# A change to a kernel

A Trainium2 kernel in Tile. Each change is traced through the code before it is run; then its result is given, and at the end why.

## The reference

~~~python
import jax, jax.numpy as jnp
from jax import lax
import numpy as np
D_MODEL = 1024
BATCH = 1
SEQ = 512
DEPTH = 1
N_Q_HEADS = 16
N_KV_HEADS = 2
HEAD_DIM = 64
Q_PER_KV = N_Q_HEADS // N_KV_HEADS
WINDOW = 128
BLOCK = 128
ROPE_THETA = 500000.0
ROPE_DIM = HEAD_DIM // 4
ATTN_W = N_Q_HEADS * HEAD_DIM
KV_W = N_KV_HEADS * HEAD_DIM
CONV_CH = D_MODEL
CONV_WIDTH = 31
D_FF = 2816
PLE_DIM = 256
EPS = 1e-6
NEG_INF = -1e30
SPLIT_SIZES = (ATTN_W, KV_W, KV_W, 2 * CONV_CH, 2 * D_MODEL)
D_IN = sum(SPLIT_SIZES)
kernel_name = "hybrid_swa_sink_conformer_conv_macaron_ple"
def rmsnorm(x, g):
    xf = x.astype(jnp.float32)
    y = xf * lax.rsqrt(jnp.mean(xf * xf, axis=-1, keepdims=True) + EPS) * g.astype(jnp.float32)
    return y.astype(x.dtype)
def layernorm(x, g, b):
    xf = x.astype(jnp.float32)
    mu = jnp.mean(xf, axis=-1, keepdims=True)
    xc = xf - mu
    var = jnp.mean(xc * xc, axis=-1, keepdims=True)
    y = xc * lax.rsqrt(var + EPS) * g.astype(jnp.float32) + b.astype(jnp.float32)
    return y.astype(x.dtype)
def swiglu(h, w_gu, w_down):
    g, u = jnp.split(h @ w_gu, 2, axis=-1)
    return (jax.nn.silu(g) * u) @ w_down
def partial_rope(t, cos, sin):
    half = ROPE_DIM // 2
    t1 = t[..., :half]
    t2 = t[..., half:ROPE_DIM]
    rot = jnp.concatenate([t1 * cos - t2 * sin, t2 * cos + t1 * sin], axis=-1)
    return jnp.concatenate([rot.astype(t.dtype), t[..., ROPE_DIM:]], axis=-1)
def rope_tables(seq):
    inv_freq = ROPE_THETA ** (-jnp.arange(0, ROPE_DIM, 2, dtype=jnp.float32) / ROPE_DIM)
    ang = jnp.arange(seq, dtype=jnp.float32)[:, None] * inv_freq[None, :]
    return jnp.cos(ang)[None, :, None, :], jnp.sin(ang)[None, :, None, :]
def sliding_window_attention(q, k, v, sinks):
    B, S = q.shape[0], q.shape[1]
    nb = S // BLOCK
    qb = q.reshape(B, nb, BLOCK, N_KV_HEADS, Q_PER_KV, HEAD_DIM)
    def band(t):
        tb = t.reshape(B, nb, BLOCK, N_KV_HEADS, HEAD_DIM)
        prev = jnp.concatenate([jnp.zeros_like(tb[:, :1]), tb[:, :-1]], axis=1)
        return jnp.concatenate([prev, tb], axis=2)
    kb, vb = band(k), band(v)
    scale = HEAD_DIM ** -0.5
    s = jnp.einsum('bnqhgd,bnkhd->bnhgqk', qb, kb,
                   preferred_element_type=jnp.float32) * scale
    qi = jnp.arange(BLOCK)[:, None]
    kj = jnp.arange(2 * BLOCK)[None, :]
    delta = qi + BLOCK - kj
    kpos = jnp.arange(nb)[:, None, None] * BLOCK + kj[None] - BLOCK
    valid = (delta >= 0) & (delta < WINDOW) & (kpos >= 0)
    s = jnp.where(valid[None, :, None, None], s, NEG_INF)
    sink = sinks.astype(jnp.float32).reshape(N_KV_HEADS, Q_PER_KV)[None, None, :, :, None, None]
    m = jnp.maximum(jnp.max(s, axis=-1, keepdims=True), sink)
    pr = jnp.exp(s - m)
    denom = jnp.sum(pr, axis=-1, keepdims=True) + jnp.exp(sink - m)
    o = jnp.einsum('bnhgqk,bnkhd->bnqhgd', pr / denom, vb.astype(jnp.float32))
    return o.reshape(B, S, ATTN_W).astype(q.dtype)
def causal_depthwise_conv(u, w_dw, b_dw):
    up = jnp.pad(u, ((0, 0), (CONV_WIDTH - 1, 0), (0, 0)))
    y = lax.conv_general_dilated(up, w_dw[:, None, :], window_strides=(1,), padding='VALID',
                                 dimension_numbers=('NWC', 'WIO', 'NWC'),
                                 feature_group_count=CONV_CH)
    return y + b_dw
def setup_inputs(seed: int = 0) -> dict:
    key = jax.random.key(seed)
    ks = jax.random.split(key, 32)
    def nrm(k, shape, scale):
        return jax.random.normal(k, shape, jnp.float32) * scale
    def gain(k, shape):
        return 1.0 + 0.05 * jax.random.normal(k, shape, jnp.float32)
    L = DEPTH
    return {
        "x": nrm(ks[0], (BATCH, SEQ, D_MODEL), 1.0),
        "p": nrm(ks[1], (DEPTH, BATCH, SEQ, PLE_DIM), 1.0),
        "ffn1_norm": gain(ks[2], (L, D_MODEL)),
        "ffn1_wgu": nrm(ks[3], (L, D_MODEL, 2 * D_FF), D_MODEL ** -0.5),
        "ffn1_wdown": nrm(ks[4], (L, D_FF, D_MODEL), D_FF ** -0.5),
        "mix_norm": gain(ks[5], (L, D_MODEL)),
        "w_in": nrm(ks[6], (L, D_MODEL, D_IN), D_MODEL ** -0.5),
        "q_norm": gain(ks[7], (L, HEAD_DIM)),
        "k_norm": gain(ks[8], (L, HEAD_DIM)),
        "sinks": nrm(ks[9], (L, N_Q_HEADS), 0.5),
        "attn_proj": nrm(ks[10], (L, ATTN_W, D_MODEL), ATTN_W ** -0.5),
        "dw_w": nrm(ks[11], (L, CONV_WIDTH, CONV_CH), CONV_WIDTH ** -0.5),
        "dw_b": nrm(ks[12], (L, CONV_CH), 0.02),
        "conv_ln_g": gain(ks[13], (L, CONV_CH)),
        "conv_ln_b": nrm(ks[14], (L, CONV_CH), 0.02),
        "conv_proj": nrm(ks[15], (L, CONV_CH, D_MODEL), CONV_CH ** -0.5),
        "w_out": nrm(ks[16], (L, D_MODEL, D_MODEL), D_MODEL ** -0.5),
        "ffn2_norm": gain(ks[17], (L, D_MODEL)),
        "ffn2_wgu": nrm(ks[18], (L, D_MODEL, 2 * D_FF), D_MODEL ** -0.5),
        "ffn2_wdown": nrm(ks[19], (L, D_FF, D_MODEL), D_FF ** -0.5),
        "ple_proj": nrm(ks[20], (L, PLE_DIM, D_MODEL), PLE_DIM ** -0.5),
        "ple_norm": gain(ks[21], (L, D_MODEL)),
        "ple_gate_norm": gain(ks[22], (L, D_MODEL)),
        "ple_gate_w": nrm(ks[23], (L, D_MODEL, D_MODEL), D_MODEL ** -0.5),
    }
def reference(x, p, ffn1_norm, ffn1_wgu, ffn1_wdown, mix_norm, w_in, q_norm, k_norm, sinks,
              attn_proj, dw_w, dw_b, conv_ln_g, conv_ln_b, conv_proj, w_out,
              ffn2_norm, ffn2_wgu, ffn2_wdown, ple_proj, ple_norm, ple_gate_norm, ple_gate_w):
    B, S = x.shape[0], x.shape[1]
    cos, sin = rope_tables(S)
    offs = np.cumsum((0,) + SPLIT_SIZES)
    for i in range(DEPTH):
        x = x + 0.5 * swiglu(rmsnorm(x, ffn1_norm[i]), ffn1_wgu[i], ffn1_wdown[i])
        h = rmsnorm(x, mix_norm[i])
        z = h @ w_in[i]
        zq, zk, zv, zc, zg = [z[..., offs[j]:offs[j + 1]] for j in range(len(SPLIT_SIZES))]
        q = rmsnorm(zq.reshape(B, S, N_Q_HEADS, HEAD_DIM), q_norm[i])
        k = rmsnorm(zk.reshape(B, S, N_KV_HEADS, HEAD_DIM), k_norm[i])
        v = zv.reshape(B, S, N_KV_HEADS, HEAD_DIM)
        q = partial_rope(q, cos, sin)
        k = partial_rope(k, cos, sin)
        a = sliding_window_attention(q, k, v, sinks[i]) @ attn_proj[i]
        ca, cb = jnp.split(zc, 2, axis=-1)
        u = ca * jax.nn.sigmoid(cb)
        u = causal_depthwise_conv(u, dw_w[i], dw_b[i])
        c = jax.nn.silu(layernorm(u, conv_ln_g[i], conv_ln_b[i])) @ conv_proj[i]
        ga, gb = jnp.split(zg, 2, axis=-1)
        merged = jax.nn.sigmoid(ga) * a + jax.nn.sigmoid(gb) * c
        x = x + merged @ w_out[i]
        x = x + 0.5 * swiglu(rmsnorm(x, ffn2_norm[i]), ffn2_wgu[i], ffn2_wdown[i])
        e = rmsnorm(p[i] @ ple_proj[i], ple_norm[i])
        gate = jax.nn.sigmoid(rmsnorm(x, ple_gate_norm[i]) @ ple_gate_w[i])
        x = x + gate * e
    return x
_drawn_inputs = setup_inputs
def setup_inputs(seed=0):
    import zlib
    import numpy as np
    out = dict(_drawn_inputs(seed))
    spreads = {}
    factors = {'ffn1_norm': 2.785,
     'mix_norm': 2.999,
     'q_norm': 8.0,
     'k_norm': 8.0,
     'sinks': 59.437,
     'dw_b': 4.876,
     'conv_ln_g': 3.26,
     'conv_ln_b': 8.0,
     'ffn2_norm': 3.318,
     'ple_gate_norm': 53.808,
     'ple_norm': 8.0}
    for name, (base, spread) in spreads.items():
        noise = np.random.default_rng([zlib.crc32(name.encode()), seed]).standard_normal(out[name].shape)
        drawn = base * np.exp(spread * noise) if base else spread * noise
        out[name] = __import__('jax').numpy.asarray(drawn.astype(out[name].dtype))
    for name, factor in factors.items():
        out[name] = (out[name] * factor).astype(out[name].dtype)
    return out
~~~

## The kernel

This version passes the check below. Parts that the changes do not touch are left out, as marked.

~~~python
import heapq
from bisect import insort
from collections import deque
from contextlib import contextmanager
import concourse.bass as bass
import concourse.tile as tile
from concourse import mybir
F32 = mybir.dt.float32
F32R = mybir.dt.float32r
I32 = mybir.dt.int32
AF = mybir.ActivationFunctionType
ALU = mybir.AluOpType
AX = mybir.AxisListType
P = 128
S = 512
NT = S // P
D = 1024
KD = D // P
# ... lines 19 to 22 left out
HD = 64
NPAIR = NH // 2
W = 128
TAPS = 31
PAD = TAPS - 1
# ... lines 28 to 30 left out
PIECE = 1024
# ... lines 32 to 47 left out
        self.name, self.shape, self.dtype, self.cls = name, tuple(shape), dtype, cls
        self.log = []
        self.left = 0
        self.after = 0.0
        self.slot = self.real = None
# ... lines 53 to 100 left out
class V:
    def __init__(self, vt, ops=()):
        self.vt, self.ops = vt, ops
# ... lines 104 to 115 left out
    def region(self):
        import numpy as np
        key = (self.vt.shape, repr(self.ops))
        if key not in _REGION:
# ... lines 120 to 140 left out
    def free(self):
# ... lines 142 to 147 left out
class Dram:
    def __init__(self, key, ops=()):
        self.key, self.ops = key, ops
    def __getitem__(self, idx):
        return Dram(self.key, self.ops + (("get", idx),))
# ... lines 153 to 171 left out
        self.name, self.ops, self.started = name, [], False
SETS = {"Exp": "e", "Sigmoid": "s", "Silu": "s"}
class Program:
    def __init__(self):
        self.ops, self.groups, self.tiles = [], [], []
        self.cur = self.behind = None
        for name, eng in (("tensor", "PE"), ("vector", "DVE"), ("scalar", "ACT"), ("gpsimd", "POOL"), ("sync", "SP"), ("flex", "FLEX")):
            setattr(self, name, Engine(self, eng))
    def tile(self, name, shape, dtype, cls):
        vt = VT(name, shape, dtype, cls)
        self.tiles.append(vt)
        return V(vt)
    @contextmanager
    def group(self, name):
        was, self.cur = self.cur, Group(name)
        self.groups.append(self.cur)
        yield
        self.cur = was
    def add(self, eng, what, a, k):
        op = Op()
        op.flex = eng == "FLEX"
        eng = "DVE" if op.flex else eng
        op.i, op.eng, op.home, op.what, op.a, op.k = len(self.ops), eng, eng, what, a, k
# ... lines 195 to 202 left out
        op.preds, op.succs = {}, []
        op.start = op.end = None
        op.done = False
        for vs, w in ((ins, False), (out, True)):
            for v in vs:
                p0, p1, m, _ = v.region()
# ... lines 209 to 221 left out
        op.outs = [v.vt for v in out]
        op.vts = list(dict.fromkeys(v.vt for v in out + ins))
        for vt in op.vts:
            vt.left += 1
        self.costs(op, "POOL" if op.flex else None)
        op.group = None
# ... lines 228 to 238 left out
    def costs(self, op, eng=None):
# ... lines 240 to 243 left out
        eng = eng or op.eng
        op.lock = eng == "POOL"
# ... lines 246 to 282 left out
        elif eng == "POOL" and op.what == "dma_start":
            op.cost, op.lat, op.lock = ADD_ISSUE, 0.0, False
            v = op.writes[0]
            op.dma = v.free() * v.shape[0] * 4 / ADD_RATE
        elif eng == "POOL":
            op.lat = 0.15
            if op.what == "tensor_tensor":
                op.cost = 0.14 + n * 2.1e-3
            elif op.what == "tensor_scalar":
                op.cost = 0.25 + n * 0.8e-3
            else:
                op.cost = 0.12 + n * 1.0e-3
        else:
            op.cost, op.lat = 0.47, 0.0
            v = (op.writes + op.reads)[0]
            op.dma = v.free() * v.shape[0] * 4 / 240e3
class Engine:
    def __init__(self, prog, name):
        self.prog, self.name = prog, name
    def __getattr__(self, what):
        def call(*a, **k):
            self.prog.add(self.name, what, a, k)
        return call
ENGINES = ("PE", "DVE", "ACT", "POOL", "SP")
def deadlines(prog, when):
    end = max(when.values()) + 12.0
    gend = {}
    for g in prog.groups:
        gend[g] = when[g.ops[-1]] + g.ops[-1].cost
    for op in reversed(prog.ops):
        if op.eng == "PE":
            ls = when[op]
        else:
            ls = end
            for v in op.reads:
                if v.vt.cls == "ps" and not v.vt.name.startswith("cz"):
                    for o, w in op.preds.items():
                        if o.eng == "PE" and w:
                            ls = min(ls, gend[o.group] + (LATE if v.vt.late else 5.0))
        for s in op.succs:
            d = s.ls
            if s.preds[op] and not s.eng == op.eng == "PE":
                d -= op.lat + (1.8 + op.dma if op.dma else 0.0)
            ls = min(ls, d - op.cost)
# ... lines 327 to 334 stand in the diff
    free = {c: deque(range(n)) for c, n in slots.items()}
    inuse = dict.fromkeys(CAPS, 0)
    ready = {e: [] for e in ENGINES}
    busy = dict.fromkeys(ENGINES, 0.0)
    hold = dict.fromkeys(ENGINES, 0.0)
    lock_dve = lock_pool = 0.0
    for op in prog.ops:
        op.npred = len(op.preds)
        op.eng = op.home
        op.start = op.end = None
        op.done = False
    for vt in prog.tiles:
        vt.slot = None
        vt.n = vt.left
    for g in prog.groups:
        g.started = False
    pending = list(prog.groups)
# ... lines 352 to 358 left out
    for op in prog.ops:
        if op.npred == 0:
            push(0.0, "ready", op)
        if op.outs and op.outs[0].after:
            push(op.outs[0].after, "wake")
# ... lines 364 to 367 left out
    left = len(prog.ops)
    idle_sp = None
    def can(op, slack):
        for vt in op.outs:
            if vt.slot is None:
                break
# ... lines 374 to 382 left out
        for c, vts in need.items():
# ... lines 384 to 416 left out
        busy[op.eng] = t + c
# ... lines 418 to 484 left out
    while left:
# ... lines 486 to 489 left out
        while events and events[0][0] <= t + 1e-9:
            _, _, kind, x = heapq.heappop(events)
# ... lines 492 to 556 left out
    return max(op.end for op in prog.ops)
def passes(n, part):
    prog = record()
# ... lines 560 to 568 left out
    for _ in range(n):
        deadlines(prog, when)
        spans.append(simulate(prog, SLOTS))
        prog.groups.sort(key=lambda g: g.ops[0].start)
# ... lines 573 to 576 left out
def plan():
    best = None
    for part in (1.0, 0.5, 0.0):
        prog, spans = passes(4, part)
        if best is None or min(spans) < best[0]:
            best = min(spans), part, spans.index(min(spans)) + 1
    prog, spans = passes(best[2], best[1])
    return prog, spans[-1]
SLOTS = {"a": 70, "raw": 4, "hi": 4, "lo": 4, "ps": 8, "k": 2, "x": 8, "c": 100000}
def record():
    nc = Program()
    def ps_tile(name):
        return nc.tile(name, [P, S], F32, "ps")
    def ftile(name):
        return nc.tile(name, [P, S], F32, "a")
    def rtile(name):
        return nc.tile(name, [P, S], F32R, "a")
# ... lines 594 to 606 left out
    def split_into(hi, lo, src, scale=None, eng=nc.vector):
        if scale is None:
            nc.scalar.activation(hi, src, AF.Copy)
            eng.tensor_tensor(lo, src, hi.bitcast(F32), op=ALU.subtract)
        else:
            nc.scalar.activation(hi, src, AF.Copy, scale=scale)
            nc.vector.scalar_tensor_tensor(
                lo, src, scale, hi.bitcast(F32), op0=ALU.mult, op1=ALU.subtract
            )
    def split(name, src, scale=None):
        hi, lo = rtile(f"{name}_h"), rtile(f"{name}_l")
# ... lines 618 to 623 stand in the diff
        for c in range(cuts):
            s = slice(c * n // cuts, (c + 1) * n // cuts)
            d = slice(off + s.start, off + s.stop)
# ... lines 627 to 632 stand in the diff
        nc.tensor.matmul(ps, w[0], x[1], start=False, stop=stop, skip_group_check=skip)
    def part(w, s):
        return w[0][:, s], w[1][:, s]
    def rsqrt(name, v, n, outs, h, b):
        y = small(f"{name}_y", n)
        nc.vector.tensor_single_scalar(
            h.bitcast(I32), v.bitcast(I32), 1, op=ALU.logical_shift_right
        )
# ... lines 641 to 644 left out
        for i in range(3):
            nc.vector.tensor_tensor(b, h, y, op=ALU.mult)
            nc.vector.tensor_tensor(b, b, y, op=ALU.mult)
            for o in outs if i == 2 else [y]:
                nc.vector.scalar_tensor_tensor(o, b, 1.5, y, op0=ALU.add, op1=ALU.mult)
    def colsum(name, accs):
        ps = ps_tile(f"{name}_cs")
        with nc.group(f"{name}_cs"):
            for t in range(NT):
                for i, acc in enumerate(accs):
                    nc.tensor.matmul(
                        ps[:, t : t + 1], acc[:, t * P : (t + 1) * P], ones[:, 0:1],
                        start=i == 0, stop=i == len(accs) - 1,
                    )
        return ps
    def mean_rstd(name, accs, n):
        ps = colsum(name, accs)
        v, r = ps[:, 8 : 8 + NT], ps[:, 16 : 16 + NT]
        nc.vector.tensor_scalar(v, ps[:, 0:NT], 1.0 / n, EPS, op0=ALU.mult, op1=ALU.add)
        rs = small(f"{name}_r", NT)
        rsqrt(name, v, NT, [r, rs], ps[:, 32 : 32 + NT], ps[:, 40 : 40 + NT])
        return r, rs
    def spread(name, rr, raw=False):
        r, rs = rr
        rh = nc.tile(f"{name}_rh", [P, NT], F32R, "c")
        nc.scalar.activation(rh, rs, AF.Copy)
        rl = r.vt_view(24, NT)
        nc.vector.tensor_tensor(rl, r, rh.bitcast(F32), op=ALU.subtract)
        ps = ps_tile(f"{name}_sp")
        dgs = []
        for part, src in (("h", r), ("l", rl)):
# ... lines 676 to 682 left out
            dgs.append(dg.rearrange("p t q -> p (t q)"))
        with nc.group(f"{name}_sp"):
            for i, dg in enumerate(dgs):
                nc.tensor.matmul(ps, ones_r, dg, start=i == 0, stop=i == 1)
        if raw:
            return ps
        rb = ftile(f"{name}_rb")
        nc.scalar.copy(rb, ps)
        return rb
    def wide_rstd(name, acc):
        parts = split(f"{name}_a", acc)
        ps, b = ps_tile(f"{name}_mb"), ps_tile(f"{name}_nb")
        with nc.group(f"{name}_mb"):
            for i, part_ in enumerate(parts):
                nc.tensor.matmul(ps, mean_r, part_, start=i == 0, stop=i == 1)
        y = ftile(f"{name}_rb")
        nc.vector.tensor_scalar(y, ps, 1.0, EPS, op0=ALU.mult, op1=ALU.add)
# ... lines 700 to 702 left out
        for _ in range(3):
# ... lines 704 to 707 left out
    class SumSq:
        def __init__(self, name):
            self.name, self.accs, self.n = name, [], 0
        def add(self, v, on_act=False, accs=1):
            n = self.n
            to = ftile(f"{self.name}_sq{n}")
            if on_act:
                nc.scalar.activation(to, v, AF.Square)
            else:
                nc.gpsimd.tensor_tensor(to, v, v, op=ALU.mult)
            if n < accs:
                self.accs.append(to)
            else:
                acc = self.accs[n % accs]
# ... lines 722 to 727 stand in the diff
            nc.scalar.activation(to, v, AF.Square)
            if n == 1:
                self.run, self.one = ps_tile(f"{self.name}_acc"), to
            else:
                a = self.one if n == 2 else self.run
                nc.vector.tensor_tensor(to if n == last else self.run, a, to, op=ALU.add)
            if n == last:
                self.accs.append(to)
    warm = ps_tile("warm")
    with nc.group("warm"):
        for _ in range(WARM):
            nc.tensor.matmul(warm[:, 0:P], ones, ones, start=True, stop=True)
    g_all = nc.tile("g_all", [P, 8, KD], F32, "c")
    nc.scalar.dma_start(g_all, Dram("gains"))
    g_ffn1, g_mix, g_ffn2, g_gate, g_ple, dwb, lng, lnb = (g_all[:, i] for i in range(8))
    nc.scalar.activation(small("table", 1), ones[:, 0:1], AF.Silu)
    x, h = [], []
    ss = SumSq("n1")
    for k in range(KD):
        x.append(nc.tile(f"x{k}", [P, S], F32, "x"))
        nc.sync.dma_start(x[k], Dram("xT")[k])
        h.append(split(f"h1_{k}", x[k], g_ffn1[:, k : k + 1]))
    acc = ps_tile("n1_acc")
    for k in range(KD):
        sq = ftile(f"n1_sq{k}")
        sq.vt.after = 14.0
        nc.scalar.activation(sq, x[k], AF.Square)
        if k == KD - 1:
            ss.accs.append(sq)
        if k:
            nc.vector.tensor_tensor(sq if k == KD - 1 else acc, acc if k > 1 else last, sq, op=ALU.add)
        last = sq
    masks = nc.tile("masks", [P, W], F32, "c")
    nc.sync.dma_start(masks, Dram("masks"))
    cs = nc.tile("cs", [P, NT, 2, 16], F32, "a")
    nc.sync.dma_start(cs, Dram("cs"))
    gq, gk, sinks = (nc.tile(n, [P, w], F32, c) for n, w, c in (("gq", HD, "a"), ("gk", HD, "a"), ("sinks", NH, "c")))
    nc.sync.dma_start(gq, Dram("gq"))
    nc.sync.dma_start(gk, Dram("gk"))
    nc.sync.dma_start(sinks, Dram("sinks"))
# ... lines 768 to 786 left out
    def sums(tag, gain, rb):
# ... lines 788 to 798 left out
        for q in range(KD // 4):
# ... lines 800 to 807 left out
            for f in range(4):
                hi, lo = split(f"{tag}_t{f}_{q}", vs[f])
# ... lines 810 to 813 left out
    def unit(name, src, n, col, forms, first=None):
        A = {}
        for b, cls in ((11, "raw"), (12, "raw"), (21, "raw"), (22, "k")):
# ... lines 817 to 823 left out
        cuts = [slice(c * half, (c + 1) * half) for c in range(2)]
        zs = [nc.tile(f"zs_{name}_{c}", [P, S], F32, "ps")[:, 0:half] for c in range(2)]
# ... lines 826 to 828 left out
            return [nc.tile(f"w{p}_{name}_{f}", [P, PIECE], F32R, p)[:, 0:n] for p in ("hi", "lo")]
# ... lines 830 to 843 left out
        def times(m, f, w, to, start):
            with nc.group(f"{name}_p{f}_{m}"):
                for k, x_ in enumerate(forms[f]):
                    c = col(k, m)
                    wk = part(w, slice(c, c + P))
# ... lines 849 to 861 left out
    def ffn(tag, wgu, wdown, h, gain, ss, after, cuts, wide, plain, mid=None):
        rb = None
        ws, gu = {}, {}
        def products(i, ks):
            if i not in gu:
                gu[i] = ps_tile(f"{tag}_g{i}"), ps_tile(f"{tag}_u{i}")
            for k in ks:
                if k % 4 == 0:
                    ws[i] = piece(wgu, 2 * i + k // 4, cuts=cuts)
                if k == ks[0]:
                    cm = nc.group(f"{tag}_gu{i}_{k}")
                    cm.__enter__()
                c = (k % 4) * 256
                for j, ps in enumerate(gu[i]):
                    mm3(
                        ps, part(ws[i], slice(c + j * P, c + (j + 1) * P)), h[k], k == 0, k == KD - 1,
                        0 if cuts > 1 and i == k == 0 else 1,
                    )
            cm.__exit__(None, None, None)
        us = {}
        def gated(i):
            pg, pu = gu[i]
# ... lines 884 to 891 left out
        def act_forms(i, u0, u1):
# ... lines 893 to 900 left out
            for n1, n2, v, sign in ((2, 3, u1, -1.0), (5, 6, t1, None), (7, 4, t2, -1.0)):
                hi, lo = split(f"{tag}_f{i}_{n1}", v, sign)
                f[n1], f[n2] = ((hi[:, t], lo[:, t]) for t in (lo_, hi_))
            acts.append(f)
        def pair(i, T, hn):
# ... lines 906 to 912 left out
            for f, m, b1, b2 in at:
# ... lines 914 to 917 left out
                elif f == 6:
                    nc.scalar.copy(v[0][:, hi_], b2)
                    nc.scalar.copy(v[1][:, hi_], b1)
                elif f == 7:
                    nc.vector.tensor_tensor(v[0][:, hi_], b1, v[0][:, hi_], op=ALU.add)
                    nc.vector.tensor_tensor(v[1][:, hi_], b2, v[1][:, hi_], op=ALU.add)
                    if m == 0:
                        nc.scalar.activation(g[0], g[0], AF.Silu)
                        nc.scalar.activation(g[1][:, hi_], g[1][:, hi_], AF.Silu, scale=-1.0)
# ... lines 927 to 929 left out
                elif m == 0:
                    nc.scalar.activation(g[1][:, lo_], b2, AF.Silu, scale=-1.0)
# ... lines 932 to 934 left out
        def down(p0, p1, halves=(0, 1)):
            np = p1 - p0
            forms = {f: [acts[p][f] for p in range(p0, p1)] for f in range(1, 8)}
            for oo in halves:
                def src(b):
                    return Dram(wdown)[((p0 // 4) * 2 + oo) * 4 + 2 * (b // 10 - 1) + b % 10 - 1][:, 0 : 2 * np * P]
                at = unit(f"{wdown}{p0}_{oo}", src, 2 * np * P, lambda k, m: (m * np + k) * P, forms)
# ... lines 942 to 950 left out
        first = None
        for k in range(KD):
            if k == (6 if cuts > 1 else 1):
                rp = spread(f"{tag}_n", mean_rstd(f"{tag}_n", ss.accs, D), True)
                rb = ftile(f"{tag}_n_rb")
                nc.scalar.copy(rb, rp)
            for i in range(2):
                products(i, [k])
# ... lines 959 to 966 stand in the diff
                ps.vt.late = True
            gated(i)
        for i in range(plain, KF, 2):
            pair(i, T, hn)
            for d in DOWNS.get(i, ()):
                down(*d)
            if mid and i == 18:
                mid()
    def next_norm(tag, gain):
# ... lines 976 to 992 stand in the diff
    def conv_gate(c):
        pb = proj(f"cb{c}", "wzc", 2 * c + 1, h2)
        sg = ftile(f"sg{c}")
        nc.vector.tensor_tensor(sg, pb, rb2, op=ALU.mult)
        nc.scalar.activation(sg, sg, AF.Sigmoid)
        nc.gpsimd.tensor_tensor(sg, sg, rb2, op=ALU.mult)
        us[c] = ftile(f"u{c}")
        nc.vector.tensor_tensor(us[c], pas[c], sg, op=ALU.mult)
        conv(c)
    def conv(c):
        u = us[c]
        ys[c] = ftile(f"y{c}")
        ext = c not in POOLCH
        y = nc.tile(f"cz{c}", [P, S], F32, "ps") if ext else ys[c]
# ... lines 1007 to 1009 left out
        for d in [*range(2, TAPS), 1] if ext else range(1, TAPS):
            wk = dww[:, c, PAD - d : TAPS - d]
            yd, ud = y[:, d:S], u[:, 0 : S - d]
            if not ext:
                t = ftile(f"ct{c}_{d}")[:, 0 : S - d]
                nc.scalar.activation(t, ud, AF.Copy, scale=wk)
                nc.gpsimd.tensor_tensor(yd, yd, t, op=ALU.add)
            elif d == 1:
                nc.vector.tensor_copy(ys[c][:, 0:1], y[:, 0:1])
                nc.vector.scalar_tensor_tensor(ys[c][:, d:S], ud, wk, yd, op0=ALU.mult, op1=ALU.add)
            else:
                nc.vector.scalar_tensor_tensor(yd, ud, wk, yd, op0=ALU.mult, op1=ALU.add)
    def heads_rsqrt(tag, zs, n, scale, psum):
        v = small(f"{tag}_v", NT * n)
        for t, z3 in enumerate(zs):
            sq = nc.tile(f"{tag}_sq{t}", [P, n, HD], F32, "a")
            nc.scalar.activation(sq, z3, AF.Square)
            nc.vector.reduce_sum(v[:, t * n : (t + 1) * n], sq, axis=AX.X)
        c = 1.0 / scale**2
        ps = ps_tile(f"{tag}_rs")
        v2 = ps[:, 0 : NT * n]
        nc.vector.tensor_scalar(v2, v, c / HD, c * EPS, op0=ALU.mult, op1=ALU.add)
        r = ps[:, 64 : 64 + NT * n] if psum else small(f"{tag}_r", NT * n)
        rsqrt(tag, v2, NT * n, [r], ps[:, 128 : 128 + NT * n], ps[:, 192 : 192 + NT * n])
        return [r[:, t * n : (t + 1) * n] for t in range(NT)]
    def rope(tag, z3, n, tab, t):
        w = nc.tile(f"{tag}_w", [P, n, 16], F32, "a")
        cos = tab[:, t, 0].unsqueeze(1).broadcast_to([P, n, 16])
        for d in (0, 8):
            sin = tab[:, t, 1, d : d + 8].unsqueeze(1).broadcast_to([P, n, 8])
# ... lines 1040 to 1066 stand in the diff
            z = nc.tile(f"zk{t}", [P, NKV, HD], F32, "a")
            p4 = pss[t].rearrange("p (b d) -> p b d", d=HD)
            r = r2k[:, t : t + 1]
            nc.scalar.activation(z, p4[:, 0:2], AF.Copy, scale=r)
            nc.scalar.activation(vf[:, t], p4[:, 2:4], AF.Copy, scale=r)
            for hh in range(NKV):
                split_into(vp[t][:, hh, hh], vp[t][:, hh, 1 - hh], p4[:, 2 + hh], scale=r)
            k3s.append(z)
        for t in range(NT - 1, 0, -1):
# ... lines 1076 to 1079 left out
        for t, k3 in enumerate(k3s):
            nc.vector.tensor_tensor(k3, k3, rk[t].unsqueeze(2).broadcast_to([P, NKV, HD]), op=ALU.mult)
            rest = k3[:, :, 16:HD]
            nc.gpsimd.tensor_tensor(rest, rest, gqk.unsqueeze(1).broadcast_to([P, NKV, HD - 16]), op=ALU.mult)
            rope(f"k{t}", k3, NKV, kcs, t)
        pt = ps_tile("kTp")
        with nc.group("kT"):
            for t, k3 in enumerate(k3s):
# ... lines 1088 to 1090 left out
    def queries(g):
        pss = token_major(f"q{g}", "wq", 4 * g, 4, 2, S)
        for t in range(NT):
            z = zq[g, t] = ftile(f"zq{g}_{t}")
            nc.scalar.activation(z, pss[t], AF.Copy, scale=r2k[:, t : t + 1])
        z3s = [zq[g, t].rearrange("p (h d) -> p h d", d=HD) for t in range(NT)]
        rq[g] = heads_rsqrt(f"q{g}", z3s, 8, HD**-0.5, False)
        for t in range(NT):
            rope(f"q{g}_{t}", z3s[t], 8, qcs, t)
    state = {}
    later = masks.unsqueeze(1).broadcast_to([P, 2, W])
    def scores(g, t):
        pt = ps_tile(f"qTp{g}_{t}")
        with nc.group(f"qT{g}_{t}"):
            for j in range(4):
                nc.tensor.transpose(pt[:, j * P : (j + 1) * P], zq[g, t][:, j * P : (j + 1) * P], ident)
        qT = split(f"qT{g}_{t}", pt)
        nb = 1 if t == 0 else 2
        t0 = t + 1 - nb
# ... lines 1110 to 1125 stand in the diff
                    nc.vector.tensor_tensor(sj, bs[hh][:, :, 0], later, op=ALU.add)
                else:
                    nc.scalar.copy(sj, bs[hh][:, :, 1])
                    nc.vector.copy_predicated(sj, later.bitcast(I32), bs[hh][:, :, 0])
            mj = m[:, 4 * jp : 4 * jp + 4].rearrange("p (j h) -> p j h", h=2)
            nc.vector.tensor_reduce(mj, s[jp], axis=AX.X, op=ALU.max, negate=True)
        nc.vector.tensor_tensor(m, m, rq[g][t], op=ALU.mult)
        nc.vector.tensor_tensor(m, m, sinks_n[:, 8 * g : 8 * g + 8], op=ALU.min)
        state[g, t] = s, m
    def softmax(g, t):
        s, m = state[g, t]
        es, den = small(f"es{g}_{t}", 8), small(f"den{g}_{t}", 8)
        nc.gpsimd.tensor_tensor(es, sinks[:, 8 * g : 8 * g + 8], m, op=ALU.add)
        nc.scalar.activation(es, es, AF.Exp)
        sis = [s[i // 4][:, i // 2 % 2, i % 2] for i in range(8)]
        for i, si in enumerate(sis):
            v = slice(i, i + 1)
            nc.scalar.activation(si, si, AF.Exp, bias=m[:, v], scale=rq[g][t][:, v], accum_out=den[:, v])
        nc.gpsimd.tensor_tensor(den, den, es, op=ALU.add)
        nc.vector.reciprocal(den, den)
        for i, si in enumerate(sis):
            if i in (6, 7):
                nc.scalar.activation(si, si, AF.Copy, scale=den[:, i : i + 1])
# ... lines 1149 to 1151 left out
    def values(g, t):
        s, _ = state[g, t]
        parts = []
        for hh in range(2):
            pt = ps_tile(f"pT{g}_{t}_{hh}")
            with nc.group(f"pT{g}_{t}_{hh}"):
                for j in range(4):
                    nc.tensor.transpose(pt[:, j * P : (j + 1) * P], s[j // 2][:, j % 2, hh], ident)
            pr = split(f"p{g}_{t}_{hh}", pt)
            if t == 0:
                parts.append((hh, vp[0], pr))
                continue
            parts.append((hh, vp[t - 1], pr))
            po = rtile(f"po{g}_{t}_{hh}h"), rtile(f"po{g}_{t}_{hh}l")
# ... lines 1166 to 1187 left out
    def attn_gate(o):
        pg = proj(f"ga{o}", "wzg", 2 * o, h2)
        sg = sga[o] = ftile(f"sga{o}")
        nc.vector.tensor_tensor(sg, pg, rb2, op=ALU.mult)
# ... lines 1192 to 1205 left out
    def conv_out_gate(o):
        pg = proj(f"gb{o}", "wzg", 2 * o + 1, h2)
        sg = sgb[o] = ftile(f"sgb{o}")
        nc.vector.tensor_tensor(sg, pg, rb2, op=ALU.mult)
        nc.scalar.activation(sg, sg, AF.Sigmoid)
    cv = []
    def conv_norm():
        accs = [ftile("ln_acc0"), ftile("ln_acc1")]
        for p in range(2):
            eng = (nc.gpsimd, nc.vector)[p]
            chans = [c for c in range(KD) if (c in POOLCH) == (p == 0)]
            eng.tensor_tensor(accs[p], ys[chans[0]], ys[chans[1]], op=ALU.add)
            for c in chans[2:]:
                eng.tensor_tensor(accs[p], accs[p], ys[c], op=ALU.add)
        nc.gpsimd.tensor_tensor(accs[0], accs[0], accs[1], op=ALU.add)
        parts = split("ln_s", accs[0])
        mub = ps_tile("ln_mb")
        with nc.group("ln_mb"):
            for i, part_ in enumerate(parts):
                nc.tensor.matmul(mub, mean_r, part_, start=i == 0, stop=i == 1)
        ssl = SumSq("ln_v")
        for c in range(KD):
            nc.vector.tensor_tensor(ys[c], ys[c], mub, op=ALU.subtract)
            ssl.add(ys[c], on_act=True, accs=2)
        rbl = spread("ln_v", mean_rstd("ln_v", ssl.accs, D))
        for c in range(KD):
            nc.vector.tensor_tensor(ys[c], ys[c], rbl, op=ALU.mult)
            nc.scalar.activation(
                ys[c], ys[c], AF.Silu, bias=lnb[:, c : c + 1], scale=lng[:, c : c + 1]
            )
            cv.append(split(f"cv{c}", ys[c]))
    pin, es = [], []
    sse = SumSq("ple")
    def embedding(i):
        if not pin:
            for k in range(KP):
                t = ftile(f"pin{k}")
                nc.sync.dma_start(t, Dram("pT")[k])
                pin.append(split(f"pin{k}", t))
        w = piece("wple", i)
        for j in range(4):
            n = 4 * i + j
            ps = ps_tile(f"e{n}")
            with nc.group(f"e{n}"):
                for k in range(KP):
# ... lines 1251 to 1265 stand in the diff
        "Q": queries,
        "a": conv_in,
        "b": conv_gate,
        "g": attn_gate,
        "p": attn_proj,
        "h": conv_out_gate,
        "L": lambda n: conv_norm(),
        "A": lambda n: scores(n // NT, n % NT),
        "E": lambda n: softmax(n // NT, n % NT),
        "V": lambda n: values(n // NT, n % NT),
# ... lines 1276 to 1279 left out
    for o in range(KD):
        pc = proj(f"cp{o}", "wcp", o, cv)
        nc.vector.tensor_tensor(sgb[o], pc, sgb[o], op=ALU.mult)
        nc.vector.tensor_tensor(mas[o], mas[o], sgb[o], op=ALU.add)
        mg.append(split(f"mg{o}", mas[o]))
    h3, ss3, after = next_norm("f2", g_ffn2)
    for o in range(KD):
        ps = proj(f"wo{o}", "wout", o, mg)
        nc.vector.tensor_tensor(x[o], ps, x[o], op=ALU.add)
        after(o)
# ... lines 1290 to 1297 stand in the diff
        n = S // 2 if o == KD - 1 else S
        for c in range(0, S, n):
            v = slice(c, c + n)
            nc.vector.tensor_tensor(gt[:, v], ps[:, v], rb4[:, v], op=ALU.mult)
            nc.scalar.activation(gt[:, v], gt[:, v], AF.Sigmoid)
            nc.vector.tensor_tensor(gt[:, v], gt[:, v], es[o][:, v], op=ALU.mult)
            nc.vector.tensor_tensor(x[o][:, v], x[o][:, v], gt[:, v], op=ALU.add)
# ... lines 1305 to 1336 stand in the diff
    prog, _ = plan()
    engines = {"PE": nc.tensor, "DVE": nc.vector, "ACT": nc.scalar, "POOL": nc.gpsimd, "SP": nc.sync}
    with (
        tc.tile_pool(name="sb", bufs=1) as sb,
        tc.tile_pool(name="few", bufs=1) as few,
        tc.tile_pool(name="psum", bufs=1, space=bass.MemoryType.PSUM) as psum,
        tc.manual_schedule(),
    ):
        def real(v):
            if isinstance(v, V):
                if v.vt.real is None:
                    pool = psum if v.vt.cls == "ps" else few if v.vt.cls == "c" else sb
                    v.vt.real = pool.tile(
                        list(v.vt.shape), v.vt.dtype, tag=f"{v.vt.cls}{v.vt.slot}", name=v.vt.name, bufs=1
                    )
                return v.real()
            if isinstance(v, Dram):
                return replay(aps[v.key], v.ops)
            return v
        made = {}
        held = turns(prog)
        sync = mybir.DependencyInfo(mybir.DependencyClass.Sync, mybir.DependencyReason.DATA)
        for op in sorted(prog.ops, key=lambda o: (o.start, o.i)):
            a = [real(v) for v in op.a]
            k = {n: real(v) for n, v in op.k.items()}
            made[op] = getattr(engines[op.eng], op.what)(*a, **k)
            if op in held:
                tc.add_manual_dep(made[op].ins, made[held[op]].ins.name, sync, reason="port")
def _layout(inputs):
    import numpy as np
    f = {k: np.asarray(v) for k, v in inputs.items()}
    def feat(v):
        return v.reshape(KD, P).T
# ... lines 1370 to 1372 left out
    def wgu(w):
        v = w.reshape(2, 4, P, 2, KF, P)
        return v.transpose(4, 0, 2, 1, 3, 5).reshape(2 * KF, P, PIECE)
# ... lines 1376 to 1388 left out
    wkv = win[:, o[1] : o[3]].reshape(2, 4, P, 2 * P).transpose(0, 2, 1, 3).reshape(2, P, PIECE)
# ... lines 1390 to 1454 left out
~~~

## The check

Each version is built for the chip and then run in the instruction-level simulator with its race detector on. The run must end, and the outputs must be finite and agree with the reference within bounds. A version can fail by a data race, a semaphore race, a deadlock, NaN or inf, wrong values, a read of memory that it has not written, or a refusal by the build. The simulator fills memory that was never written with NaN and refuses most reads of bytes that still belong to an earlier tile. Tile gives a tile its slot at its first write; tiles of one tag take their slots in the order in which the code first writes them, while other ready work may be reordered; a deadlock over slots is found when the kernel is built.

## Change 1, to the kernel above

~~~diff
--- before.py
+++ after.py
@@ -327,8 +327,13 @@
         if op.outs and op.outs[0].cls in ("hi", "lo"):
             ls -= MARGIN
         op.ls = ls
+SUMMED = dict(wzc=0, wzg=0, wgate=0)
 WINDOW = 10
-PLAIN = 4, 2
+WHOLE = True
+INSB = ()
+DONE = 0, 1, 4, 5, 2, 3, 6, 7
+CUT = 4
+PLAIN = 6, 4
 DOWNS = {8: [(0, 4)], 20: [(4, 8), (8, 11)]}
 SPARE = 0, 1, 3, 6
 def simulate(prog, slots):
@@ -618,6 +623,8 @@
         split_into(hi, lo, src, scale)
         return hi, lo
     def piece(key, i, n=PIECE, off=0, cuts=1):
+        if key in SUMMED and i >= SUMMED[key]:
+            return residue(key, i)
         raw = nc.tile(f"raw_{key}{i}", [P, PIECE], F32, "raw")
         hi = nc.tile(f"whi_{key}{i}", [P, PIECE], F32R, "hi")
         lo = nc.tile(f"wlo_{key}{i}", [P, PIECE], F32R, "lo")
@@ -627,6 +634,15 @@
             nc.sync.dma_start(raw[:, s], Dram(key)[i][:, d])
             split_into(hi[:, s], lo[:, s], raw[:, s], eng=nc.flex if key in FLEX else nc.vector)
         return hi, lo
+    def residue(key, i):
+        raw = nc.tile(f"raw_{key}{i}", [P, PIECE], F32, "raw")
+        hi = nc.tile(f"whi_{key}{i}", [P, PIECE], F32R, "hi")
+        rest = nc.tile(f"wlo_{key}{i}", [P, PIECE], F32R, "lo")
+        nc.sync.dma_start(raw, Dram(key)[i])
+        nc.scalar.activation(rest, raw, AF.Copy, scale=-1.0)
+        nc.scalar.activation(hi, raw, AF.Copy)
+        nc.gpsimd.dma_start(rest, raw, accum_op=ALU.add)
+        return hi, rest
     def mm3(ps, w, x, start, stop, first=1, skip=False):
         nc.tensor.matmul(ps, w[first], x[0], start=start, stop=False, skip_group_check=skip)
         nc.tensor.matmul(ps, w[1 - first], x[0], start=False, stop=False, skip_group_check=skip)
@@ -722,6 +738,14 @@
                 eng = nc.gpsimd if n % accs == 0 else nc.vector
                 eng.tensor_tensor(acc, acc, to, op=ALU.add)
             self.n += 1
+        def in_sbuf(self, v, last):
+            n = self.n = self.n + 1
+            to = ftile(f"{self.name}_sq{n}")
+            nc.scalar.activation(to, v, AF.Square)
+            if n == 1:
+                self.accs.append(to)
+            else:
+                nc.flex.tensor_tensor(self.accs[0], self.accs[0], to, op=ALU.add)
         def in_psum(self, v, last):
             n = self.n = self.n + 1
             to = ftile(f"{self.name}_sq{n}")
@@ -959,8 +983,8 @@
                 first = first or nc.groups[-1].ops[0]
         for i in range(plain):
             if i > 1:
-                products(i, range(4))
-                products(i, range(4, KD))
+                for k in range(0, KD, CUT):
+                    products(i, range(k, k + CUT))
         T, hn = sums(tag, gain, rp)
         for i in range(plain):
             for ps in gu[i]:
@@ -976,17 +1000,30 @@
         h, ss = [None] * KD, SumSq(f"{tag}_ss")
         def after(o):
             h[o] = split(f"{tag}_h{o}", x[o], gain[:, o : o + 1])
-            ss.in_psum(x[o], KD)
+            (ss.in_sbuf if tag in INSB else ss.in_psum)(x[o], KD)
         return h, ss, after
     h2, ss2, after = next_norm("mix", g_mix)
     ffn("f1", "wgu1", "wd1", h, g_ffn1, ss, after, 4, False, PLAIN[0])
-    def proj(tag, key, i, h, nk=KD):
+    def proj(tag, key, i, h, nk=KD, cuts=1):
         w = piece(key, i)
         ps = ps_tile(tag)
-        with nc.group(tag):
-            for k in range(nk):
-                mm3(ps, part(w, slice(k * P, (k + 1) * P)), h[k], k == 0, k == nk - 1)
+        for c in range(cuts):
+            v = slice(c * S // cuts, (c + 1) * S // cuts)
+            with nc.group(f"{tag}_{c}"):
+                for k in range(nk):
+                    mm3(ps[:, v], part(w, slice(k * P, (k + 1) * P)), part(h[k], v), k == 0, k == nk - 1)
         return ps
+    def proj2(tag, key, os, h):
+        out = {}
+        for n in range(2):
+            for o in os:
+                if n == 0:
+                    out[o] = piece(key, o), ps_tile(f"{tag}{o}")
+                w, ps = out[o]
+                with nc.group(f"{tag}{o}_{n}"):
+                    for k in DONE[4 * n : 4 * n + 4]:
+                        mm3(ps, part(w, slice(k * P, (k + 1) * P)), h[k], k == DONE[0], k == DONE[-1])
+        return {o: ps for o, (w, ps) in out.items()}
     us, ys, pas = [None] * KD, [None] * KD, [None] * KD
     def conv_in(c):
         pas[c] = proj(f"ca{c}", "wzc", 2 * c, h2)
@@ -1040,27 +1077,25 @@
             nc.gpsimd.tensor_tensor(w[:, :, d : d + 8], z3[:, :, 8 - d : 16 - d], sin, op=ALU.mult)
         nc.gpsimd.tensor_tensor(z3[:, :, 0:16], z3[:, :, 0:16], cos, op=ALU.mult)
         nc.gpsimd.tensor_tensor(z3[:, :, 0:16], z3[:, :, 0:16], w, op=ALU.add)
-    def token_major(tag, key, i0, n_pieces, kper, n):
+    def token_major(tag, key, i0, n_pieces, kper, n, ks=range(KD)):
         per = S // n
         banks = [ps_tile(f"{tag}b{b}") for b in range(NT // per)]
         pss = [banks[t % len(banks)][:, (t // len(banks)) * n :][:, 0:n] for t in range(NT)]
         ws = [piece(key, i0 + i) for i in range(n_pieces)]
         with nc.group(tag):
-            for t0 in range(0, NT, len(banks)):
-                for i in range(n_pieces):
-                    for kk in range(kper):
-                        k = i * kper + kk
-                        wk = part(ws[i], slice(kk * n, (kk + 1) * n))
-                        for t in range(t0, t0 + len(banks)):
-                            xk = part(h2[k], slice(t * P, (t + 1) * P))
-                            mm3(pss[t], xk, wk, k == 0, k == KD - 1)
+            for k in ks:
+                i, kk = divmod(k, kper)
+                wk = part(ws[i], slice(kk * n, (kk + 1) * n))
+                for t in range(NT):
+                    xk = part(h2[k], slice(t * P, (t + 1) * P))
+                    mm3(pss[t], xk, wk, k == ks[0], k == ks[-1], skip=per > 1)
         return pss
     kT = [rtile(f"kT{p}") for p in "hl"]
     vd = [nc.tile(f"v{t}", [P, 2, NKV, 2, HD], F32R, "a") for t in range(NT)]
     vp, dv = [v[:, 0] for v in vd], [v[:, 1] for v in vd]
     vf = nc.tile("vf", [P, NT, NKV, HD], F32, "a")
     def keys_values():
-        pss = token_major("kv", "wkv", 0, 2, 4, 2 * P)
+        pss = token_major("kv", "wkv", 0, 2, 4, 2 * P, DONE)
         norm2()
         k3s = []
         for t in range(NT):
@@ -1110,16 +1145,24 @@
         s = [nc.tile(f"s{g}_{t}_{i}", [P, 2, 2, W], F32, "a") for i in range(2)]
         m = small(f"m{g}_{t}", 8)
         keys = slice(t0 * W, (t + 1) * W)
+        bss = []
         for jp in range(2):
             banks = [ps_tile(f"sc{g}_{t}_{jp}{hh}") for hh in range(2)]
             bs = [b.rearrange("p (j c k) -> p j c k", j=2, c=2) for b in banks]
-            with nc.group(f"sc{g}_{t}_{jp}"):
+            bss.append(bs)
+            if not (WHOLE and jp):
+                cm = nc.group(f"sc{g}_{t}_{jp}")
+                cm.__enter__()
+            if 1:
                 for j in range(2):
                     cols = slice((2 * jp + j) * P, (2 * jp + j + 1) * P)
                     for n, (a, b) in enumerate(((1, 0), (0, 0), (0, 1))):
                         for hh in range(2):
                             r = slice(hh * HD, (hh + 1) * HD)
                             nc.tensor.matmul(bs[hh][:, j, 0:nb], qT[a][r, cols], kT[b][r, keys], start=n == 0, stop=n == 2)
+            if not WHOLE or jp:
+                cm.__exit__(None, None, None)
+        for jp, bs in enumerate(bss):
             for hh in range(2):
                 sj = s[jp][:, :, hh]
                 if t == 0:
@@ -1251,15 +1294,13 @@
                     c = (j * KP + k) * P
                     mm3(ps, part(w, slice(c, c + P)), pin[k], k == 0, k == KP - 1)
             e = ftile(f"es{n}")
-            nc.scalar.copy(e, ps)
+            nc.scalar.activation(e, ps, AF.Copy, scale=g_ple[:, n : n + 1])
             es.append(e)
             sse.add(ps, on_act=True)
         if len(es) == KD:
             rbe = spread("ple", mean_rstd("ple", sse.accs, D))
             for o in range(KD):
-                nc.vector.scalar_tensor_tensor(
-                    es[o], es[o], g_ple[:, o : o + 1], rbe, op0=ALU.mult, op1=ALU.mult
-                )
+                nc.flex.tensor_tensor(es[o], es[o], rbe, op=ALU.mult)
     steps = {
         "e": embedding,
         "K": lambda n: keys_values(),
@@ -1290,8 +1331,9 @@
     h4, ss4, after4 = next_norm("pg", g_gate)
     ffn("f2", "wgu2", "wd2", h3, g_ffn2, ss3, after4, 1, False, PLAIN[1], lambda: [embedding(i) for i in range(2)])
     rb4 = None
+    gates = proj2("pg", "wgate", (0, 1), h4)
     for o in range(KD):
-        ps = proj(f"pg{o}", "wgate", o, h4)
+        ps = gates[o] if o in gates else proj(f"pg{o}", "wgate", o, h4, cuts=2 if o == KD - 1 else 1)
         if o == 0:
             rb4 = wide_rstd("pg", ss4.accs[0])
         gt = ftile(f"gt{o}")
@@ -1305,32 +1347,15 @@
             nc.sync.dma_start(Dram("out")[o][:, v], x[o][:, v])
     return nc
 def turns(prog):
-    held, last, vec, free, busy = {}, {}, [], {}, 0.0
-    for vt in prog.tiles:
-        vt.ops = []
-    for op in prog.ops:
-        for vt in op.vts:
-            vt.ops.append(op)
+    held, vec, seen = {}, [], -1
     for op in sorted(prog.ops, key=lambda o: (o.start, o.i)):
-        ready = max((o.end for o in op.preds), default=0.0)
-        for vt in op.outs:
-            slot = vt.cls, vt.slot
-            was = last.get(slot)
-            if was is not vt:
-                free[slot] = max((o.end for o in was.ops), default=0.0) if was else 0.0
-                last[slot] = vt
-            if vt.ops[0] is op:
-                ready = max(ready, free[slot])
         if op.eng == "DVE" and op.lock:
             vec.append(op)
-        if op.eng == "POOL":
-            if op.lock and op.start > max(ready, busy) + 0.05:
-                for o in reversed(vec[-40:]):
-                    if o.start + o.cost <= op.start + 0.05:
-                        if o.start + o.cost > max(ready, busy):
-                            held[op] = o
-                        break
-            busy = op.start + op.cost
+        if op.eng == "POOL" and op.lock:
+            for n in range(len(vec) - 1, seen, -1):
+                if vec[n].start + vec[n].cost <= op.start + 0.05:
+                    held[op], seen = vec[n], n
+                    break
     return held
 def hybrid_layer(tc, aps):
     nc = tc.nc
~~~

### Trace

1. The diff, hunk by hunk.
- a. New constants `SUMMED`, `WHOLE`, `INSB = ()`, `DONE = 0, 1, 4, 5, 2, 3, 6, 7`, `CUT = 4`; `PLAIN` goes from `4, 2` to `6, 4`.
- b. `piece` sends keys `wzc`, `wzg`, `wgate` to `residue`.
- c. `residue`: tags `raw`, `hi`, `lo`; two ScalarE copies and an accumulating GpSimd DMA into `rest`.
- d. `SumSq.in_sbuf` added.
- e. `ffn` products looped by `CUT`.
- f. `after` picks `in_sbuf` or `in_psum`; `proj` gains `cuts`; `proj2` added, two `ps` tiles.
- g. `token_major` loop reordered: k outside, all four t inside, `skip=per > 1`; `keys_values` passes `DONE`. Banks `kvb0`, `kvb1`, and the q banks.
- h. `scores`: both jp in one group, four `sc` banks, evacuation afterwards.
- i. `embedding`: the gain moves into the copy out of PSUM.
- j. The gate loop uses `proj2` for o = 0, 1 and `cuts=2` for o = 7.
- k. `turns` rewritten; it feeds `add_manual_dep`.

2. Hunk g, kv call. `token_major("kv", "wkv", 0, 2, 4, 2 * P, DONE)` gives n = 256, `per = S // n` = 2, so `NT // per` = 2 banks. `pss = [banks[t % len(banks)][:, (t // len(banks)) * n :][:, 0:n] ...]` places t = 0 in bank 0 columns 0:256, t = 1 in bank 1 columns 0:256, t = 2 in bank 0 columns 256:512, t = 3 in bank 1 columns 256:512. Each `ps_tile` is `[P, S]` fp32, 2 KiB per partition, one whole bank. Every output covers 128 partitions, all four quadrants.

3. Old order. `for t0 in range(0, NT, len(banks))` ran t = 0, 1 through all eight k, then t = 2, 3. When t = 2 started, t = 0 in the same bank had finished, so a bank held one open group at a time.

4. New order, first trip k = `DONE[0]` = 0. `mm3(pss[t], xk, wk, k == ks[0], k == ks[-1], skip=per > 1)` has `start` true for all four t. `mm3` passes `start=start` to its first matmul and `start=False` to the other two. The sequence on TensorE:
- t = 0: start on bank 0, three matmuls, columns 0:256 hold the k = 0 product with bits set.
- t = 1: the same on bank 1.
- t = 2: start on bank 0, columns 256:512.
- t = 3: start on bank 1, columns 256:512.

5. Does the start of t = 2 disturb t = 0? The Trainium skill, "PSUM — Partial Sum Buffer", states that a first matmul clears the written-bits of the whole 2 KiB bank on the quadrants it writes, whichever columns it addresses, and that a later matmul without the flag overwrites where the bit is clear. It also states that matmuls start and complete in program order. After the k = 0 trip, bank 0 columns 0:256 and bank 1 columns 0:256 keep their data with bits clear.

6. Second trip, k = 1: `divmod(1, 4)` = (0, 1), `wk` is columns 256:512 of piece 0. For t = 0 the first matmul has `start=False` and finds clear bits, so it overwrites the k = 0 product; the next two add. t = 1 loses its k = 0 product likewise. t = 2 and t = 3 find set bits and add. Middle trip k = 4: `divmod` = (1, 0), columns 0:256 of piece 1, all four add. Last trip k = 7: (1, 3), columns 768:1024, `stop` true. Tokens 0 to 255 end with seven of eight feature chunks in K and V, an error of about √(1/8), a third of the value. It is finite, every column is written, and it reaches `k3s`, `vf` and `vp`, then the scores and the output.

7. Does the group check stop it? `skip=per > 1` is true here and reaches `skip_group_check=skip` on the matmuls, so the group check is switched off on these instructions. The flag changes no `start` value. The simulator follows the written-bits, so the lost product shows up as numbers.

8. Hunk g, q calls. `token_major(f"q{g}", "wq", 4 * g, 4, 2, S)` has `per` = 1, four banks, one t per bank. `divmod(k, 2)` reproduces `k = i * kper + kk`, and the old `t0` loop had one trip. The order is unchanged.

9. Hunks b, c. `rest` is written by `nc.scalar.activation(rest, raw, AF.Copy, scale=-1.0)` over all 1024 columns, giving minus the rounded weight. `nc.gpsimd.dma_start(rest, raw, accum_op=ALU.add)` adds `raw`, leaving raw minus hi, the value `split_into` put in `lo`. The Trainium skill, "DMA: Bandwidth & Descriptors", ties accumulation, and a cast such as a float32r destination, to GpSimd, which is the queue used. It warns that a write landing inside an accumulate is lost. The writers of `rest` are the copy and the DMA on one tile, which Tile orders write after write, and the matmuls read after the DMA. The cost branch `eng == "POOL" and op.what == "dma_start"` exists; `ADD_ISSUE` and `ADD_RATE` are defined, if at all, in lines left out. How the DMA rounds the sum into float32r the Trainium skill does not say; any effect is on the low part.

10. Hunks d, e. `INSB = ()` leaves `in_sbuf` uncalled. `range(0, KD, 4)` yields `range(0, 4)` and `range(4, 8)`, the two old calls. `PLAIN` 6 and 4 are even, so `range(plain, KF, 2)` still reaches i = 8, 18 and 20. With plain = 6 the `gu` tiles number 12 against 8 `ps` slots. Each is freed by `gated(i)`, which needs `rb`, made inside the first k loop. The position of `sums` in the text holds none of the `gu` banks unless it reads `gu`; its body and the slot test in `can` are left out.

11. Hunk f. `proj` with `cuts=2` writes columns 0:256 through k = 7, then starts columns 256:512 of the same bank. The second start clears bits of a finished group and leaves its data. If the planner interleaved the two groups the fault of step 5 would recur; the group ordering lines are left out. `proj2` gives each o its own bank, with start at k = 0 in n = 0 and stop at k = 7 in n = 1; `DONE` covers all eight k once.

12. Hunk h. One group now writes four banks before any read: `cm` opens at jp = 0 and closes at jp = 1. Within a bank, j = 0 finishes its three matmuls (`stop=n == 2`) before j = 1 starts. Four slots are needed at once out of eight. The reads use `bs` from `enumerate(bss)`, matching `s[jp]`.

13. Hunks i, j. `sse.add(ps, on_act=True)` still squares the unscaled `ps`, and `e` carries `g_ple[:, n]` with n = o, so the product e·g·rbe is the same. `g_ple` is loaded with `g_all` at the start. `es[o]` and `rbe` are `ftile`s in SBUF, legal if flex lands on GpSimd. `rb4` is still made at o = 0.

14. Hunk k. Each held edge makes a GpSimd op follow a VectorE op that sorts earlier by start, so `made[held[op]]` exists and the edge points backward in the emitted order; no cycle forms. The edges that `turns` makes are port turns, not data ordering.

15. Weighing. The lost k = 0 product in `kvb0` and `kvb1` (steps 4 to 7) occurs on every schedule, since it lies inside one group in program order. Possible earlier stops are a refusal of the float32r accumulating DMA or a slot shortage at plain = 6, neither shown by the printed lines. The build should go through, the run should end finite, and K and V for tokens 0 to 255 should put the output out of bounds.

Verdict before the run: it gives wrong values (chance of passing: 4 in 100).

### Result

The version gave wrong values.

~~~text
output 0 (1, 512, 1024): relative error 4.595e-01 (under 2e-2 is asked for); farthest at (0, 36, 15): 27.778547286987305 for -7.70933198928833
~~~

## Trying a fix

Steps 4 to 6 of the trace found this fault. The relative error of 4.595e-01 and the farthest point (0, 36, 15), at token 36 of `pss[0]`, fit it. A repair has to leave one start per bank, on the first tile written there.

~~~diff
--- before.py
+++ after.py
@@ -1089,5 +1089,5 @@
                 for t in range(NT):
                     xk = part(h2[k], slice(t * P, (t + 1) * P))
-                    mm3(pss[t], xk, wk, k == ks[0], k == ks[-1], skip=per > 1)
+                    mm3(pss[t], xk, wk, k == ks[0] and t < len(banks), k == ks[-1], skip=per > 1)
         return pss
     kT = [rtile(f"kT{p}") for p in "hl"]
~~~

The starts of t = 0 and 1 clear both banks; t = 2 and 3 then find clear bits, overwrite at k = 0 and add afterwards, so all eight products survive. The q calls have four banks and keep every start. The new dependence is on t = 0 and 1 staying first within the group. A smaller error from `residue` could have been hidden, but the build and run already finished, so a pass is likely. Chance of passing: 88 in 100.

The patched version passed the check.

The pass confirms that the `start` of t = 2 and 3 was the fault. The patch cures it in the simulator (it was not run on a chip) and gives up nothing of the change. "A repair has to leave one start per bank" is too strong: the old loop had two starts per bank, one after the other. `cuts=2` in `proj` shares a bank too and relies on its groups not interleaving.

## Why change 1 failed

The rule is the one of step 5: a first matmul clears the written-bits of its whole bank on the quadrants it writes, and a later one without the flag overwrites where a bit is clear. Earlier, `for t0 in range(0, NT, len(banks))` kept one open sum per bank. By the page that step 5 names, a chip gives the same wrong sums without an error (not run).

The trace in hindsight. Steps 4 to 6 decided it, and they hold. The pass of the patched version, which keeps `residue` and `PLAIN = 6, 4`, settles in the simulator the doubts on the float32r accumulating DMA and on slots at plain = 6. It also keeps `cuts=2`, so the risk of step 11 did no visible harm on the schedule that ran; another schedule is untested. Left-out lines carried step 10 (`KF`, `gated`, `sums`, `can`), step 11 (group ordering) and the claim in step 15 that a group keeps program order, on which the patch rests too. Left open there: step 7 took the effect of `skip_group_check` from its name; the build and the run did go through.

To carry over. When a matmul loop nest is reordered, for example so that k moves outside the output loop, list which outputs share a PSUM bank and a 32-partition quadrant of it, and check that no `start=True` lands there while another group in that bank and quadrant is still open, above all where `skip_group_check` is switched on.
